# A change to a kernel

A Trainium2 kernel in Tile for eight cores. Each change is traced through the code before it is run; then its result is given, and at the end why.

## The inputs

From the reference program:

~~~python
D_MODEL = 2048
BATCH = 1
SEQ = 512
DEPTH = 1
MIX_W = D_MODEL
POOL_W = MIX_W // 4
POOL_WINDOWS = (2, 4, 8, 16)
POOL_GROUP = POOL_W // len(POOL_WINDOWS)
GLA_W = MIX_W // 4
GLA_HEADS = 4
GLA_DV = GLA_W // GLA_HEADS
GLA_DK = GLA_DV // 2
GLA_RANK = 16
GLA_GATE_NORM = 16.0
GLA_CHUNK = 64
NSA_W = MIX_W // 2
NSA_HEAD_DIM = 64
NSA_HEADS = NSA_W // NSA_HEAD_DIM
NSA_GROUPS = 4
NSA_KV_W = NSA_GROUPS * NSA_HEAD_DIM
CMP_BLOCK = 32
CMP_STRIDE = 16
CMP_HIDDEN = 256
SLC_BLOCK = 64
N_SELECT = 16
WINDOW = 512
NSA_QBLOCK = 32
FORCE_BONUS = 100.0
FFN_HIDDEN = -(-8 * D_MODEL // (3 * 256)) * 256
EPS = 1e-6
IN_SIZES = (
    POOL_W,
    GLA_HEADS * GLA_DK,
    GLA_HEADS * GLA_DK,
    GLA_W,
    GLA_W,
    GLA_RANK,
    NSA_W,
    NSA_KV_W, NSA_KV_W,
    NSA_KV_W, NSA_KV_W,
    NSA_KV_W, NSA_KV_W,
    NSA_HEADS * 3,
)
IN_W = sum(IN_SIZES)
kernel_name = 'hybrid_pool_gla_nsa_block'
_drawn_inputs = setup_float32
def setup_float32(seed: int = 0) -> dict:
    key = jax.random.key(0)
    ks = jax.random.split(key, 20)
    f32 = jnp.float32
    nrm = lambda k, shape, scale: jax.random.normal(k, shape, f32) * scale
    L, D = DEPTH, D_MODEL
    return {
        'x': nrm(ks[0], (BATCH, SEQ, D), 1.0),
        'c': nrm(ks[1], (BATCH, D), 1.0),
        'norm_mix_gain': 1.0 + nrm(ks[2], (L, D), 0.05),
        'norm_ffn_gain': 1.0 + nrm(ks[3], (L, D), 0.05),
        'w_mod': nrm(ks[4], (L, D, 6 * D), 0.5 * D ** -0.5),
        'b_mod': nrm(ks[5], (L, 6 * D), 0.02),
        'w_in': nrm(ks[6], (L, D, IN_W), D ** -0.5),
        'w_out': nrm(ks[7], (L, MIX_W, D), MIX_W ** -0.5),
        'pool_w': nrm(ks[8], (L, len(POOL_WINDOWS), POOL_GROUP, POOL_GROUP), POOL_GROUP ** -0.5),
        'pool_scale': 1.0 + nrm(ks[9], (L, POOL_W), 0.1),
        'gla_w_gk_up': nrm(ks[10], (L, GLA_RANK, GLA_HEADS * GLA_DK), GLA_RANK ** -0.5),
        'gla_b_gk': nrm(ks[11], (L, GLA_HEADS * GLA_DK), 0.02),
        'gla_norm_gain': 1.0 + nrm(ks[12], (L, GLA_DV), 0.05),
        'nsa_q_gain': 1.0 + nrm(ks[13], (L, NSA_HEAD_DIM), 0.05),
        'nsa_k_gain': 1.0 + nrm(ks[14], (L, 3, NSA_HEAD_DIM), 0.05),
        'nsa_cmp_pos': nrm(ks[15], (L, 2, CMP_BLOCK, NSA_HEAD_DIM), 0.02),
        'nsa_cmp_w1': nrm(ks[16], (L, 2, CMP_BLOCK * NSA_HEAD_DIM, CMP_HIDDEN), (CMP_BLOCK * NSA_HEAD_DIM) ** -0.5),
        'nsa_cmp_w2': nrm(ks[17], (L, 2, CMP_HIDDEN, NSA_HEAD_DIM), CMP_HIDDEN ** -0.5),
        'w_ffn_in': nrm(ks[18], (L, D, 2 * FFN_HIDDEN), D ** -0.5),
        'w_ffn_out': nrm(ks[19], (L, FFN_HIDDEN, D), FFN_HIDDEN ** -0.5),
    }
def setup_float32(seed=0):
    import zlib
    import numpy as np
    out = dict(_drawn_inputs(seed))
    spreads = {}
    factors = {'norm_mix_gain': 4.135,
     'norm_ffn_gain': 3.877,
     'pool_scale': 4.072,
     'gla_w_gk_up': 3.573,
     'gla_b_gk': 38.889,
     'gla_norm_gain': 8.0,
     'nsa_q_gain': 8.0,
     'nsa_k_gain': 8.0,
     'nsa_cmp_pos': 34.26}
    for name, (base, spread) in spreads.items():
        noise = np.random.default_rng([zlib.crc32(name.encode()), seed]).standard_normal(out[name].shape)
        drawn = base * np.exp(spread * noise) if base else spread * noise
        out[name] = jnp.asarray(drawn.astype(out[name].dtype))
    for name, factor in factors.items():
        out[name] = (out[name] * factor).astype(out[name].dtype)
    return out
def setup_inputs():
    return {k: jnp.asarray(v).astype(jnp.bfloat16) for k, v in setup_float32(0).items()}
~~~

## The kernel

This version passes the check below. Parts that the changes do not touch are left out, as marked.

~~~python
from contextlib import ExitStack
import ml_dtypes
import numpy as np
import concourse.bass as bass
import concourse.tile as tile
from concourse import mybir
BF = mybir.dt.bfloat16
F32 = mybir.dt.float32
ACT = mybir.ActivationFunctionType
ALU = mybir.AluOpType
AX = mybir.AxisListType
GROUPS = [list(range(8))]
NEG = -30000.0
EPS = 1e-6
ds = bass.ds
def input_shard_spec():
    ab = ("core_a", "core_b")
    all8 = ("core_a", "core_b", "hbm")
    return {
        "norm_mix_gain": (None, all8),
        "norm_ffn_gain": (None, all8),
        "w_out": (None, None, all8),
# ... lines 23 to 29 left out
def _tables():
    q = np.arange(128)
    ident = np.eye(128)
    mask_q = np.where(q[None, :] > q[:, None], NEG, 0.0)
    mask_k = mask_q.T.copy()
    blk = np.kron(np.eye(2), np.ones((64, 64)))
    j = np.arange(64)
    gmask = np.tile(np.where(j[:, None] <= j[None, :], 1.0, 0.0), (2, 1))
# ... lines 38 to 43 left out
    cmask_k[:32] = cm.T
    shared = np.concatenate([ident, mask_q, mask_k, blk, gmask, cmask_q, cmask_k], axis=1)
    krow = np.zeros((5, 544))
    krow[0] = 1.0
# ... lines 48 to 74 left out
def kernel(tc, ins, outs):
    with ExitStack() as ctx:
        _body(ctx, tc, tc.nc, ins, outs[0])
def _body(ctx, tc, nc, ins, out):
# ... lines 79 to 84 left out
    pid = nc.partition_id()
    grp = pid // 2
    par = pid % 2
    last_op = {}
    ordered = [False]
    def chain_on(engine, fn):
        def call(*args, **kw):
            i = fn(*args, **kw)
            if ordered[0] and engine in last_op:
                tc.add_manual_dep(
                    i.ins,
                    last_op[engine].ins.name,
                    mybir.DependencyInfo(mybir.DependencyClass.NoSync, mybir.DependencyReason.SCHED_ONLY),
                    reason="issue order",
                )
            last_op[engine] = i
            return i
        return call
    class Ordered:
        def __init__(self, engine, nm):
            self.engine, self.nm = engine, nm
        def __getattr__(self, name):
            return chain_on(self.nm, getattr(self.engine, name))
    act = chain_on("act", nc.scalar.activation)
    V = Ordered(nc.vector, "dve")
    G = nc.gpsimd
    PE = nc.tensor
    def sync_dep(later, earlier):
        tc.add_manual_dep(
            later.ins,
            earlier.ins.name,
            mybir.DependencyInfo(mybir.DependencyClass.Sync, mybir.DependencyReason.DATA),
            reason="issue order",
        )
    def after(later, earlier):
        tc.add_manual_dep(
            later.ins,
            earlier.ins.name,
            mybir.DependencyInfo(mybir.DependencyClass.NoSync, mybir.DependencyReason.SCHED_ONLY),
            reason="issue order",
        )
# ... lines 126 to 129 left out
    def psP(shape=(128, 512), dtype=F32):
        return psp.tile(list(shape), dtype, tag="pp", name="pp")
    def psG(shape=(128, 512), dtype=F32):
        return psg.tile(list(shape), dtype, tag="pg", name="pg")
    def psS(shape=(128, 512), dtype=F32):
        return pss.tile(list(shape), dtype, tag="ps", name="ps")
    last_pe = [None]
    strict = [False]
    def chained(i):
        if strict[0] and last_pe[0] is not None:
            after(i, last_pe[0])
        last_pe[0] = i
        return i
    def mm(*args, **kw):
        return chained(PE.matmul(*args, **kw))
    def tp(*args):
        return chained(PE.transpose(*args))
    def warm(n, psum=None):
        p = (psum or psP)()
        for _ in range(n):
            mm(p[:], lhsT=ident, rhs=shared[:, 0:512], start=True, stop=True)
    P = lambda shape, dt, name: persist.tile(shape, dt, name=name)
    shared = P([128, 1216], BF, "shared")
    ident = shared[:, 0:128]
    mask_q = shared[:, 128:256]
    mask_k = shared[:, 256:384]
    blk1 = shared[:, 384:512]
    gmask = shared[:, 512:576]
    cmask_q = shared[:, 576:704]
    cmask_k = shared[:, 704:1216]
# ... lines 160 to 181 left out
    rowA = row[:]
    prm = P([128, 16], F32, "prm")
    big = ctx.enter_context(tc.sbuf_pool(name="big", bufs=1))
    right = ExitStack()
    keep = ctx.enter_context(tc.sbuf_pool(name="keep", bufs=1, side="right"))
    proj = right.enter_context(tc.sbuf_pool(name="proj", bufs=1, side="right"))
    hT = proj.tile([128, 16, 512], BF, name="hT")
    wT = proj.tile([128, 16, 390], BF, name="wT")
    xo = proj.tile([128, 4, 256], BF, name="xo")
    wdp = ExitStack()
    wD = wdp.enter_context(tc.sbuf_pool(name="wd", bufs=1, side="right")).tile([128, 16, 592], BF, name="wD")
    wmA = keep.tile([128, 2, 16, 256], BF, name="wmA", tag="wma")
# ... lines 194 to 202 left out
    def send(dst, src, pattern):
        sem = next(sem_it)
        inc = c1.remote_dma_broadcast_einops(dst, src, remote_sem=sem, repeat=pattern)
        return lambda: c1.wait_inc(sem, inc, acquire=[dst])
    ep = persist
    x_sb = [big.tile([128, 2048], BF, name=f"x_sb{i}", offset=4096 * i) for i in range(4)]
    cc = ep.tile([128, 16], BF, name="cc")
    brow = ep.tile([8, 256], BF, name="brow")
    bcol = ep.tile([128, 2, 8], F32, name="bcol")
    sqj = [big.tile([128, 2048], BF, name=f"sqj{i}", offset=16384 + 4096 * i) for i in range(2)]
    ssx = ep.tile([128, 8], F32, name="ssx")
    modA = ep.tile([128, 8, 4], F32, name="modA")
    modc = ep.tile([128, 4], F32, name="modc")
    cs = ep.tile([128, 16], F32, name="cs")
    ct = ep.tile([128, 16], F32, name="ct")
# ... lines 218 to 224 left out
    def load_x(i):
        return nc.sync.dma_start(x_sb[i][:], ins["x"][0, i * 128 : (i + 1) * 128, :])
# ... lines 227 to 232 left out
    raw = keep.tile([128, 8], BF, name="raw")
    cw2 = keep.tile([128, 2, 2, 64], BF, name="cw2")
    gkup = keep.tile([128, 2, 64], BF, name="gkup")
    pw = keep.tile([128, 64], BF, name="pw")
    band = keep.tile([128, 3, 128], BF, name="band")
    posr = keep.tile([16, 2, 128], BF, name="posr")
# ... lines 239 to 244 left out
    G.dma_start(raw[0:64, 4:5], pcol(ins["gla_norm_gain"][:, :]))
    V.memset(prm[64:128, 2:3], 0.0)
    V.memset(prm[0:64, 8:9], 0.125)
    V.memset(prm[64:128, 8:9], 1.0)
    V.memset(prm[0:64, 9:10], 1.0 / 16)
    V.memset(prm[64:128, 9:10], -1.0 / 16)
    V.memset(eps_t[:], EPS)
    V.memset(one_t[:], 1.0)
    V.memset(ones_bf[:], 1.0)
    V.memset(zeros_bf[:], 0.0)
    V.memset(ones8[:], 1.0)
    V.tensor_copy(id32[:], ident)
    def log_sigmoid(dst, src, tmp):
        act(tmp, src, ACT.Abs)
        act(tmp, tmp, ACT.Exp, scale=-1.0)
        act(tmp, tmp, ACT.Ln, bias=one_t[0 : tmp.shape[0], :])
        V.scalar_tensor_tensor(dst, src, 0.0, tmp, op0=ALU.min, op1=ALU.subtract)
    log_sigmoid(cs[:], cc[:], ct[:])
    act(cs[:], cs[:], ACT.Exp)
    V.tensor_mul(csb[:], cs[:], cc[:])
    pb0 = psG((128, 2, 8), BF)
    for h in range(2):
        tp(pb0[:, h, :], brow[:, h * 128 : h * 128 + 128], ident[0:8, 0:8])
    V.tensor_copy(bcol[:], pb0[:])
    def x_stat(i):
        act(sqj[i % 2][:], x_sb[i][:], ACT.Square, accum_out=ssx[:, i : i + 1])
        act(ssx[:, 4 + i : 5 + i], ssx[:, i : i + 1], ACT.Ln, scale=1.0 / 2048, bias=eps_t[:])
        act(ssx[:, 4 + i : 5 + i], ssx[:, 4 + i : 5 + i], ACT.Exp, scale=-0.5)
    def x_scale(i):
        V.tensor_scalar(x_sb[i][:], x_sb[i][:], ssx[:, 4 + i : 5 + i], None, op0=ALU.mult)
    def x_half(i, hf, on_act=False):
        pt = (psS if hf else psP)((128, 8, 128), BF)
        for k in range(8):
            kk = hf * 8 + k
            tp(pt[:, k, :], x_sb[i][:, kk * 128 : (kk + 1) * 128], ident)
        dst = hT[:, hf * 8 : hf * 8 + 8, i * 128 : (i + 1) * 128]
        if on_act:
            act(dst, pt[:], ACT.Copy)
        else:
            V.tensor_copy(dst, pt[:])
    def x_modulate(t, ks, on_act=False):
        for k in ks:
            r, h = k // 2, k % 2
            v = hT[:, k, 256 * t : 256 * t + 256]
            if on_act:
                act(v, v, ACT.Identity, scale=modA[:, r, 2 + h : 3 + h], bias=modA[:, r, h : h + 1])
            else:
                V.tensor_scalar(v, v, modA[:, r, 2 + h : 3 + h], modA[:, r, h : h + 1], op0=ALU.mult, op1=ALU.add)
    strict[0] = ordered[0] = True
    x_stat(0)
    x_stat(1)
    pA = psG((128, 4))
    def mod_a(j):
        for h in range(2):
            for k in range(16):
                mm(pA[:, 2 * j + h : 2 * j + h + 1], lhsT=wmA[:, j, k, h * 128 : h * 128 + 128], rhs=csb[:, k : k + 1], start=(k == 0), stop=(k == 15))
    x_scale(0)
    x_half(0, 0)
    x_half(0, 1)
    mod_a(0)
    x_scale(1)
    x_half(1, 0)
    mod_a(1)
    V.tensor_tensor(modc.rearrange("p (j h) -> p j h", j=2), pA.rearrange("p (j h) -> p j h", j=2), bcol[:, :, 0:2].rearrange("p h j -> p j h"), op=ALU.add)
    V.scalar_tensor_tensor(modc[:, 2:4], modc[:, 2:4], 1.0, bcol[:, :, 6], op0=ALU.add, op1=ALU.mult)
    pr0 = psG((128, 128))
    tp(pr0[0:4, :], modc[:], id32[:])
    rowA_w = V.tensor_copy(rowA, pr0[0:4, :])
    got_a = send(gatA, rowA, "R q p -> S q R p")
    trig_a = c1.last_trigger
    x_half(1, 1)
    after(G.tensor_copy(prm[:, 3:4], raw[:, 3:4]), trig_a)
    got_a()
    after(G.dma_start(raw[64:128, 4:5], pcol(ins["pool_scale"][:, :])), trig_a)
    for r in range(2):
        after(G.dma_start(raw[64 * r : 64 * r + 64, 1:2], pcol(ins["nsa_k_gain"][0, r + 1 : r + 2, :])), trig_a)
        after(G.dma_start(raw[64 * r : 64 * r + 64, 0:1], pcol(ins["nsa_q_gain"][:, :])), trig_a)
    after(G.dma_start(raw[0:64, 2:3], pcol(ins["nsa_k_gain"][0, 0:1, :])), trig_a)
    after(G.dma_start(posr[:], ins["nsa_cmp_pos"][0].rearrange("v (j a) d -> j v (a d)", a=2)), trig_a)
    for kv in range(2):
        after(G.dma_start(cw2[:, kv], ins["nsa_cmp_w2"][0, kv].rearrange("(j p) h -> p j h", p=128)), trig_a)
    x_stat(2)
    x_stat(3)
    warm(2, psG)
    pm = psG((128, 8, 4))
    for r in range(8):
        tp(pm[:, r, :], gatA[:, r, :], id32[0:4, 0:4])
    V.tensor_copy(modA[:], pm[:])
    warm(4, psG)
    after(G.tensor_copy(prm[:, 0:2], raw[:, 0:2]), trig_a)
    after(G.tensor_copy(prm[0:64, 2:3], raw[0:64, 2:3]), trig_a)
    after(G.tensor_copy(prm[:, 4:5], raw[:, 4:5]), trig_a)
    G.tensor_scalar(prm[:, 0:1], prm[:, 0:1], 0.125, None, op0=ALU.mult)
    win = ins["w_in"][0].rearrange("(k p) n -> p k n", p=128)
    def wcol(dst, off, w, eng=nc.sync):
        return eng.dma_start(dst, win[:, :, ds(off, w)])
    cols = [
        (wD[:, :, 512:576], 1536 + pid * 64, 64),
        (wD[:, :, 576:592], 2048, 16),
        (wD[:, :, 384:448], 512 + grp * 64, 64),
        (wD[:, :, 448:512], 768 + grp * 64, 64),
        (wD[:, :, 256:320], 3088 + grp * 64, 64),
        (wD[:, :, 320:384], 3344 + grp * 64, 64),
        (wD[:, :, 128:192], 3600 + grp * 64, 64),
        (wD[:, :, 192:256], 4112 + grp * 64, 64),
        (wD[:, :, 0:128], 2064 + pid * 128, 128),
        (wT[:, :, 134:198], 1024 + pid * 64, 64),
        (wT[:, :, 198:262], 1088 + grp * 128 - par * 64, 64),
        (wT[:, :, 262:390], grp * 128, 128),
        (wT[:, :, 0:64], 3856 + grp * 64, 64),
        (wT[:, :, 64:128], 4368 + grp * 64, 64),
        (wT[:, :, 128:134], 4624 + pid * 6, 6),
    ]
    loads = [wcol(*c) for c in cols]
    sync_dep(loads[0], rowA_w)
    for a, b in zip([first[-1]] + loads, loads):
        after(b, a)
    cw1 = keep.tile([128, 2, 16, 256], BF, name="cw1", tag="wma")
    for kv in range(2):
        after(nc.sync.dma_start(cw1[:, kv], ins["nsa_cmp_w1"][0, kv].rearrange("(j p) h -> p j h", p=128)), loads[-1])
    wo = ins["w_out"][0]
    def load_wmb(j):
        nc.sync.dma_start(wmB[j], wmod[:, :, j + 2, ds(pid * 256, 256)])
    load_wmb(0)
    load_wmb(1)
    after(nc.sync.dma_start(wout[:, :, 0, :], wo[1024:2048].rearrange("(r p) n -> p r n", p=128)), loads[-1])
    after(nc.sync.dma_start(wout[0:64, :, 1, :], wo[512:1024].rearrange("(r p) n -> p r n", p=64)), loads[-1])
    after(nc.sync.dma_start(wout[64:128, :, 1, :], wo[0:512].rearrange("(r p) n -> p r n", p=64)), loads[-1])
    bmB = bcol
    wk = ExitStack()
    wp = wk.enter_context(tc.sbuf_pool(name="wp", bufs=1))
    W = lambda shape, dt, name, **kw: wp.tile(shape, dt, name=name, **kw)
    kaug = W([69, 1056], BF, "kaug")
    qaug = W([69, 3, 2, 512], BF, "qaug")
    after(G.dma_start(kaug[64:69, :], t_kr[:, :]), trig_a)
    after(G.dma_start(qaug[64:69], t_qr.rearrange("c r (b h t) -> c r b h t", b=3, h=2)[ds(pid, 1)].rearrange("o r b h t -> (o r) b h t")), trig_a)
    def proj_d(c0, w):
        p = psP()
        for k in range(16):
            mm(p[0:w, :], lhsT=wD[:, k, c0 : c0 + w], rhs=hT[:, k, :], start=(k == 0), stop=(k == 15))
        return p
    def proj_half(p, c0, w, t, ks=range(16)):
        cols = slice(256 * t, 256 * t + 256)
        for k in ks:
            mm(p[0:w, cols], lhsT=wD[:, k, c0 : c0 + w], rhs=hT[:, k, cols], start=(k == 0), stop=(k == 15))
    pgl, pqk = psP(), psP()
    x_modulate(0, range(4))
    x_scale(2)
    x_modulate(0, range(12, 16), True)
    x_modulate(0, range(4, 8))
    x_half(2, 0, True)
    x_half(2, 1)
    x_scale(3)
    proj_half(pgl, 512, 80, 0, range(8))
    x_modulate(0, range(8, 12))
    x_half(3, 0)
    x_half(3, 1, True)
    proj_half(pgl, 512, 80, 0, range(8, 16))
    proj_half(pqk, 384, 128, 0)
    for k in range(16):
        x_modulate(1, [k], k % 3 == 2)
    proj_half(pgl, 512, 80, 1)
    proj_half(pqk, 384, 128, 1)
    strict[0] = ordered[0] = False
    lowT = W([128, 512], BF, "lowT", tag="lt")
    glr = big.tile([64, 512], F32, name="glr", offset=40448)
    V.tensor_copy(lowT[64:80, :], pgl[64:80, :])
    V.tensor_copy(glr[:], pgl[0:64, :])
    pz = psG()
    mm(pz[:], lhsT=gkup[64:80].rearrange("p a b -> p (a b)"), rhs=lowT[64:80, :], start=True, stop=True)
    zz = W([128, 512], F32, "zz")
    ftmp = big.tile([128, 512], F32, name="ftmp", offset=42496)
    gsl = big.tile([64, 512], F32, name="gsl", offset=38400)
    V.tensor_scalar(zz[:], pz[:], prm[:, 3:4], None, op0=ALU.add)
    log_sigmoid(zz[:], zz[:], ftmp[:])
    vkv = W([128, 4, 2, 65], BF, "vkv")
    gvu = W([128, 4, 256], BF, "gvu")
    gatesr = W([128, 4, 6], F32, "gatesr")
    G.memset(vkv[:, :, :, 64:65], 1.0)
    rst = W([128, 512], BF, "rst")
    G.memset(rst[:], 1.0)
    G.memset(rst.rearrange("p (c t) -> p c t", t=64)[:, :, 0:1], 0.0)
    bcs = big.tile([128, 512], F32, name="bcs", offset=32768)
    V.tensor_tensor_scan(bcs[:], rst[:], zz[:], 0.0, op0=ALU.mult, op1=ALU.add)
    bv = bcs.rearrange("p (c t) -> p c t", t=64)
    dif = zz.rearrange("p (c t) -> p c t", t=64)
    V.tensor_tensor(dif, bv, bv[:, :, 31:32].to_broadcast([128, 8, 64]), op=ALU.subtract)
    V.tensor_scalar(zz[:], zz[:], 1280.0, -1280.0, op0=ALU.min, op1=ALU.max)
    act(zz[:], zz[:], ACT.Exp, scale=prm[:, 9:10])
    qk = W([128, 512], BF, "qk")
    V.scalar_tensor_tensor(qk[:], pqk[:], prm[:, 8:9], zz[:], op0=ALU.mult, op1=ALU.mult)
    kt0 = W([64, 512], BF, "kt0")
    V.tensor_copy(kt0[:], qk[64:128, :])
    alp = W([64, 8], F32, "alp")
    V.tensor_tensor(alp[:, 0:7], bv[0:64, 0:7, 63], bv[0:64, 0:7, 31], op=ALU.subtract)
    V.tensor_tensor(alp[:, 0:7], alp[:, 0:7], bv[0:64, 1:8, 31], op=ALU.add)
    act(alp[:, 0:7], alp[:, 0:7], ACT.Exp, scale=1.0 / 16)
    qh = W([64, 7, 64], BF, "qh")
    V.tensor_tensor(qh[:], qk[0:64, 64:512].rearrange("p (c t) -> p c t", t=64), alp[:, 0:7].unsqueeze(2).to_broadcast([64, 7, 64]), op=ALU.mult)
    def head_norm(p):
        sq = W([128, 512], BF, "sqo", bufs=2)
        act(sq[:], p[:], ACT.Square)
        p2 = psS()
        mm(p2[:], lhsT=blk1, rhs=sq[:], start=True, stop=True)
        r = W([128, 512], F32, "rr", bufs=2)
        act(r[:], p2[:], ACT.Ln, scale=1.0 / 64, bias=eps_t[:])
        act(r[:], r[:], ACT.Exp, scale=-0.5)
        return r
    att = ExitStack()
    pc = proj_d(256, 128)
    pk = proj_d(128, 128)
    pk_end = last_pe[0]
    ppos = psS((128, 2, 16), BF)
    for kv in range(2):
        after(tp(ppos[:, kv, :], posr[:, kv, :], ident[0:16, 0:16]), pk_end)
    posT = W([128, 2, 16], BF, "posT")
    V.tensor_copy(posT[:], ppos[:])
    bks = []
    for kv in range(2):
        sl = slice(64 * kv, 64 * kv + 64)
        two = big.tile([128, 512], BF, name=f"two{kv}", offset=24576 + 1024 * kv)
        V.memset(two[64:128, 511:512], 0.0)
        act(two[0:64, :], pc[sl, :], ACT.Copy)
        V.tensor_copy(two[64:128, 0:511], pc[sl, 1:512])
        bk = big.tile([128, 16, 31], BF, name=f"bk{kv}", offset=26624 + 1024 * kv)
        tv = two.rearrange("p (n j r) -> p r j n", j=8, r=2)[:, 0]
        for hf in range(2):
            V.tensor_tensor(bk[:, 8 * hf : 8 * hf + 8, :], tv[:, :, hf : hf + 31], posT[:, kv, 8 * hf : 8 * hf + 8].unsqueeze(2).to_broadcast([128, 8, 31]), op=ALU.add)
        bks.append(bk)
    r = head_norm(pk)
    for b in range(2):
        sl = slice(64 * b, 64 * b + 64)
        V.scalar_tensor_tensor(kaug[0:64, 32 + 512 * b : 544 + 512 * b], pk[sl, :], prm[sl, 1:2], r[sl, :], op0=ALU.mult, op1=ALU.mult)
    pq = proj_d(0, 128)
    r = head_norm(pq)
    for h in range(2):
        sl = slice(64 * h, 64 * h + 64)
        V.scalar_tensor_tensor(qaug[0:64, 0, h, :], pq[sl, :], prm[sl, 0:1], r[sl, :], op0=ALU.mult, op1=ALU.mult)
        for b in (1, 2):
            G.tensor_copy(qaug[0:64, b, h, :], qaug[0:64, 0, h, :])
    log_sigmoid(gsl[:], glr[:], ftmp[0:64, :])
    act(gsl[:], gsl[:], ACT.Exp)
    G.tensor_mul(gsl[:], gsl[:], glr[:])
    G.dma_start(xo[:], ins["x"][0].rearrange("(i p) d -> p i d", p=128)[:, :, ds(pid * 256, 256)])
    wdp.close()
    lp = att.enter_context(tc.sbuf_pool(name="att", bufs=1, reuse_waits="tile"))
    L = lambda shape, dt, name, **kw: lp.tile(shape, dt, name=name, **kw)
    tok_p = {}
    def tok(i, lo=0, hi=16):
        if lo == 0:
            tok_p[i] = psP()
        p = tok_p[i]
        for k in range(lo, hi):
            mm(p[:, 0:390], lhsT=hT[:, k, i * 128 : (i + 1) * 128], rhs=wT[:, k, :], start=(k == 0), stop=(k == 15))
        if hi < 16:
            return
        act(vkv[:, i, :, 0:64], p[:, 0:128].rearrange("p (b d) -> p b d", b=2), ACT.Copy)
        V.tensor_copy(gatesr[:, i, :], p[:, 128:134])
        V.tensor_copy(gvu[:, i, :], p[:, 134:390])
    def mod_b(j):
        pB = psG((128, 2))
        for h in range(2):
            for k in range(16):
                mm(pB[:, h : h + 1], lhsT=wmB[j][:, k, h * 128 : h * 128 + 128], rhs=csb[:, k : k + 1], start=(k == 0), stop=(k == 15))
        return V.tensor_tensor(modv[:, 2 * j : 2 * j + 2], pB[:], bmB[:, :, 2 + j], op=ALU.add)
    mx = W([128, 2, 3, 2, 2], BF, "mx")
    PT = [{}, {}]
    def pass1(t, b):
        q0 = 256 * t
        if b == 0:
            s = psS((128, 2, 2, 32))
            for h in range(2):
                for i in range(2):
                    qs = qaug[:, 0, h, q0 + 128 * i : q0 + 128 * i + 128]
                    mm(s[:, h, i, :], lhsT=qs, rhs=kaug[:, 0:32], start=True, stop=False)
                    mm(s[:, h, i, :], lhsT=ident, rhs=cmask_q[:, (2 * t + i) * 32 : (2 * t + i) * 32 + 32], start=False, stop=True)
            mf = W([128, 2, 2], F32, "mf", bufs=2)
            V.tensor_reduce(mf[:], s[:], axis=AX.X, op=ALU.max)
            V.tensor_scalar(mx[:, t, 0], mf[:], -15000.0, -1.0, op0=ALU.max, op1=ALU.mult)
        else:
            k0 = 32 + 512 * (b - 1)
            for h in range(2):
                for i in range(2):
                    n = 128 * (2 * t + i + 1)
                    s = psS()
                    qs = qaug[:, b, h, q0 + 128 * i : q0 + 128 * i + 128]
                    mm(s[:, 0:n], lhsT=qs, rhs=kaug[:, k0 : k0 + n], start=True, stop=False)
                    mm(s[:, n - 128 : n], lhsT=ident, rhs=mask_q, start=False, stop=True)
                    V.tensor_reduce(mx[:, t, b, h, i : i + 1], s[:, 0:n], axis=AX.X, op=ALU.max, negate=True)
    def mrow(t, b):
        q0 = 256 * t
        pmx = psS((128, 2, 2, 128))
        for h in range(2):
            for i in range(2):
                mm(pmx[64:65, h, i, :], lhsT=mx[:, t, b, h, i : i + 1], rhs=ident, start=True, stop=True)
        act(qaug[64:65, b, :, q0 : q0 + 256], pmx[64:65].rearrange("p h i q -> p h (i q)"), ACT.Copy)
    def pass2(t, b, heads=(0, 1)):
        q0 = 256 * t
        if b == 0:
            s = psP((128, 2, 256))
            for h in range(2):
                mm(s[0:32, h, :], lhsT=kaug[:, 0:32], rhs=qaug[:, 0, h, q0 : q0 + 256], start=True, stop=False)
                mm(s[0:32, h, :], lhsT=ident[:, 0:32], rhs=cmask_k[:, q0 : q0 + 256], start=False, stop=True)
            pp = L([32, 2, 256], BF, "ppc", bufs=2)
            act(pp[:], s[0:32], ACT.Exp)
            PT[t][0] = pp
            return
        k0 = 32 + 512 * (b - 1)
        for h in heads:
            for g in range(t + 1):
                s = psP()
                c0 = 0
                for k in (2 * g, 2 * g + 1):
                    lo = max(128 * k, q0)
                    n = q0 + 256 - lo
                    diag = 128 * k >= q0
                    mm(s[:, c0 : c0 + n], lhsT=kaug[:, k0 + 128 * k : k0 + 128 * k + 128], rhs=qaug[:, b, h, lo : lo + n], start=True, stop=not diag)
                    if diag:
                        mm(s[:, c0 : c0 + 128], lhsT=ident, rhs=mask_k, start=False, stop=True)
                    PT[t][b, h, k] = (c0, lo)
                    c0 += n
                pp = L([128, c0], BF, f"pp{t}{b}{h}{g}")
                act(pp[:], s[:, 0:c0], ACT.Exp)
                for k in (2 * g, 2 * g + 1):
                    PT[t][b, h, k] = (pp, *PT[t][b, h, k])
    def pv(i):
        t = i // 2
        q0 = 256 * t
        o = psS((128, 6, 65))
        for h in range(2):
            mm(o[:, 3 * h, :], lhsT=PT[t][0][:, h, i * 128 - q0 : i * 128 - q0 + 128], rhs=vcmp[:], start=True, stop=True)
        for h in range(2):
            for b in (1, 2):
                for k in range(i + 1):
                    pp, c0, lo = PT[t][b, h, k]
                    c = c0 + i * 128 - lo
                    mm(o[:, 3 * h + b, :], lhsT=pp[:, c : c + 128], rhs=vkv[:, k, b - 1, :], start=(k == 0), stop=(k == i))
        dn = L([128, 6], F32, "dn", bufs=2)
        V.tensor_scalar(dn[:], o[:, :, 64], 1e-30, None, op0=ALU.max)
        V.reciprocal(dn[:], dn[:])
        V.tensor_mul(dn[:], dn[:], gates[:, i, :])
        ob = L([128, 3, 2, 64], BF, "ob", bufs=4)
        V.tensor_tensor(ob.rearrange("p b h d -> p h b d"), o[:, :, 0:64].rearrange("p (h b) d -> p h b d", b=3), dn.rearrange("p (h b) -> p h b", b=3).unsqueeze(3).to_broadcast([128, 2, 3, 64]), op=ALU.mult)
        return ob
    def turn(i, ob):
        t = i // 2
        pt = psG((128, 128))
        for b in range(3):
            mm(pt[:], lhsT=ob[:, b].rearrange("p h d -> p (h d)"), rhs=ident, start=(b == 0), stop=(b == 2))
        act(mixN[t][:, (i % 2) * 128 : (i % 2) * 128 + 128], pt[:], ACT.Copy)
    def send_n(t):
        return send(mallN[t][:], mixN[t][:], "R p f -> S p R f")
    R = [None, None]
    po_t = {}
    sqs = {}
    def out_shared(t):
        q0 = 256 * t
        p = po_t[t] = [(psS if t else psP)((128, 256)) for _ in range(2)]
        for m in range(2):
            for r_ in range(8):
                mm(p[m][:], lhsT=wout[:, r_, 1, m * 128 : m * 128 + 128], rhs=mallG[t][:, r_, :], start=(r_ == 0), stop=False)
    def out_own(t):
        q0 = 256 * t
        p = po_t[t]
        sq = W([128, 512], BF, "sqo", bufs=2).rearrange("p (a q) -> p a q", a=2)
        for m in range(2):
            for r_ in range(8):
                mm(p[m][:], lhsT=wout[:, r_, 0, m * 128 : m * 128 + 128], rhs=mallN[t][:, r_, :], start=False, stop=(r_ == 7))
            V.scalar_tensor_tensor(x1[:, m, q0 : q0 + 256], p[m][:], modv[:, m : m + 1], xown[:, m, q0 : q0 + 256], op0=ALU.mult, op1=ALU.add)
            V.tensor_scalar(y[t][:, m, 0:256], x1[:, m, q0 : q0 + 256], modv[:, 4 + m : 5 + m], None, op0=ALU.mult)
        sqs[t] = sq
        for m in range(2):
# ... lines 617 to 620 left out
    def row_sums(t):
        p2 = psG((128, 256))
        for m in range(2):
            mm(p2[0:1, :], lhsT=ones_bf[:, 0:1], rhs=sqs[t][:, m, :], start=(m == 0), stop=(m == 1))
        act(ssr[t][:], p2[0:1, :], ACT.Copy)
        return send(ssg[t][:], ssr[t][:], "R o f -> S (R o) f")
    def rstd(t):
        pR = psG((128, 256))
        mm(pR[:], lhsT=ones8[:], rhs=ssg[t][:], start=True, stop=True)
        R[t] = lw.tile([128, 256], F32, name=f"R{t}")
        act(R[t][:], pR[:], ACT.Ln, scale=1.0 / 2048, bias=eps_t[:])
        act(R[t][:], R[t][:], ACT.Exp, scale=-0.5)
    osb = zz
    dT = W([128, 512], BF, "dT", tag="lt")
    wst = big.tile([64, 7, 128], F32, name="wst", offset=34816)
    wsb = W([64, 7, 128], BF, "wsb")
    def gla_u(i):
        for r_ in range(2):
            c = 2 * i + r_
            if c == 7:
                break
            b0 = 64 * r_
            u = psG((128, 128))
            mm(u[0:64, :], lhsT=ktm[b0 : b0 + 64, i, :], rhs=gvu[b0 : b0 + 64, i, 0:128], start=True, stop=True)
            if c == 0:
                V.tensor_copy(wst[:, 0, :], u[0:64, :])
            else:
                V.scalar_tensor_tensor(wst[:, c, :], wst[:, c - 1, :], alp[:, c - 1 : c], u[0:64, :], op0=ALU.mult, op1=ALU.add)
            act(wsb[:, c, :], wst[:, c, :], ACT.Copy)
    def gla_o(i):
        p = psG((128, 2, 128))
        mm(p[:, 0, :], lhsT=gvu[:, i, 0:128], rhs=at[:, i, :], start=True, stop=False)
        for c in (2 * i, 2 * i + 1):
            if c:
                mm(p[:, 0, 64 * (c % 2) : 64 * (c % 2) + 64], lhsT=wsb[:, c - 1, :], rhs=qh[:, c - 1, :], start=False, stop=(c % 2 == 1))
        mm(p[:, 1, :], lhsT=gvu[:, i, 128:256], rhs=band[:, 0 if i == 0 else 1, :], start=True, stop=(i == 0))
        if i:
            mm(p[:, 1, :], lhsT=gvu[:, i - 1, 128:256], rhs=band[:, 2, :], start=False, stop=True)
        sl = slice(i * 128, i * 128 + 128)
        act(osb[:, sl], p[:, 0, :], ACT.Copy)
        V.tensor_copy(dT[:, sl], p[:, 1, :])
    def gla_sq(t):
        sqo = W([128, 512], BF, "sqo", bufs=2)
        act(sqo[:, 0:256], osb[:, 256 * t : 256 * t + 256], ACT.Square)
        return sqo
    def gla_end(t, sqo):
        sl = slice(256 * t, 256 * t + 256)
        pr = psG((128, 2, 256))
        mm(pr[:, 0, :], lhsT=ones_bf[:], rhs=sqo[:, 0:256], start=True, stop=True)
        mm(pr[64:128, 1, :], lhsT=pw[:], rhs=dT[:, sl], start=True, stop=True)
        rr = W([128, 512], F32, "rr", bufs=2)
        act(rr[0:64, 0:256], pr[0:64, 0, :], ACT.Ln, scale=1.0 / 128, bias=eps_t[0:64, :])
        act(rr[0:64, 0:256], rr[0:64, 0:256], ACT.Exp, scale=-0.5)
        V.tensor_scalar(mixG[t][64:128, :], pr[64:128, 1, :], prm[64:128, 4:5], None, op0=ALU.mult)
        return rr
    def gla_fin(t, rr):
        sl = slice(256 * t, 256 * t + 256)
        V.tensor_mul(gsl[:, sl], gsl[:, sl], rr[0:64, 0:256])
        V.scalar_tensor_tensor(mixG[t][0:64, :], osb[0:64, sl], prm[0:64, 4:5], gsl[:, sl], op0=ALU.mult, op1=ALU.mult)
    gates = W([128, 4, 6], F32, "gates")
    gtmp = W([128, 4, 6], F32, "gtmp")
    def gate(t):
        sl = slice(2 * t, 2 * t + 2)
        log_sigmoid(gates[:, sl, :], gatesr[:, sl, :], gtmp[:, sl, :])
        act(gates[:, sl, :], gates[:, sl, :], ACT.Exp)
        if t == 0:
            for h in range(2):
                V.memset(gates[0:31, 0, 3 * h : 3 * h + 1], 0.0)
    def send_gl(t):
        return send(mallG[t][:], mixG[t][:], "R p f -> S p R f")
    strict[0] = ordered[0] = True
    filled = [0]
    def idle(n):
        i, k = divmod(filled[0], 16)
        assert k
        for _ in range(n):
            mm(tok_p[i + 1][:, 0:390], lhsT=zeros_bf[:], rhs=wT[:, 0, :], start=False, stop=False)
    def fill(n):
        while n > 0 and filled[0] < 48:
            i, k = divmod(filled[0], 16)
            take = min(n, 16 - k)
            tok(i + 1, k, k + take)
            filled[0] += take
            n -= take
    tok(0)
    ph = psS((128, 4, 32))
    for kv in range(2):
        for hf in range(2):
            for j in range(16):
                mm(ph[:, kv * 2 + hf, 0:31], lhsT=cw1[:, kv, j, hf * 128 : hf * 128 + 128], rhs=bks[kv][:, j, :], start=(j == 0), stop=(j == 15))
    hid = W([128, 4, 32], F32, "hid")
    htmp = W([128, 4, 32], F32, "htmp")
    hls = W([128, 4, 32], F32, "hls")
    hsb = W([128, 4, 32], BF, "hsb")
    c31 = slice(0, 31)
    V.tensor_copy(hid[:, :, c31], ph[:, :, c31])
    log_sigmoid(hls[:, :, c31], hid[:, :, c31], htmp[:, :, c31])
    act(hls[:, :, c31], hls[:, :, c31], ACT.Exp)
    V.tensor_mul(hsb[:, :, c31], hls[:, :, c31], hid[:, :, c31])
    pass1(0, 1)
    fill(2)
    pkv = psS((128, 2, 64))
    for kv in range(2):
        for hf in range(2):
            mm(pkv[0:31, kv, :], lhsT=hsb[:, kv * 2 + hf, c31], rhs=cw2[:, kv, hf, :], start=(hf == 0), stop=(hf == 1))
    vcmp = W([32, 65], BF, "vcmp")
    kcn = W([32, 64], BF, "kcn")
    ssc = W([32, 2], F32, "ssc")
    G.memset(vcmp[:], 0.0)
    G.memset(kcn[:], 0.0)
    V.tensor_copy(vcmp[0:31, 0:64], pkv[0:31, 1, :])
    G.memset(vcmp[:, 64:65], 1.0)
    act(htmp[0:31, 0:2, :].rearrange("p a b -> p (a b)"), pkv[0:31, 0, :], ACT.Square, accum_out=ssc[0:31, 0:1])
    act(ssc[0:31, 1:2], ssc[0:31, 0:1], ACT.Ln, scale=1.0 / 64, bias=eps_t[0:31, :])
    act(ssc[0:31, 1:2], ssc[0:31, 1:2], ACT.Exp, scale=-0.5)
    V.tensor_scalar(kcn[0:31, :], pkv[0:31, 0, :], ssc[0:31, 1:2], None, op0=ALU.mult)
    fill(2)
    mod_b(0)
    load_wmb(2)
    f1 = ins["w_ffn_in"][0].rearrange("(k p) n -> p k n", p=128)
    wfa = big.tile([128, 16, 256], BF, name="wfa", offset=0)
    wfb = big.tile([128, 16, 384], BF, name="wfb", offset=8192)
    wfg = big.tile([128, 16, 384], BF, name="wfg", offset=20480)
    flow = []
    def paced(dst, src):
        flow.append(nc.sync.dma_start(dst, src))
        if len(flow) > 2:
            sync_dep(flow[-1], flow[-3])
    def load_f1(dst, off, w):
        for hf in range(2):
            ks = slice(8 * hf, 8 * hf + 8)
            paced(dst[:, ks], f1[:, ks, ds(pid * 704 + off, w)])
    load_f1(wfa, 64, 256)
    fill(2)
    pass1(0, 2)
    fill(2)
    ptk = psG((128, 4, 64), BF)
    for i in range(4):
        tp(ptk[:, i, :], kt0[:, i * 128 : (i + 1) * 128], ident[0:64, 0:64])
    ktm = W([128, 4, 64], BF, "ktm")
    V.tensor_copy(ktm[:], ptk[:])
    pa = psG((128, 4, 64))
    for c in range(8):
        b0 = 64 * (c % 2)
        mm(pa[b0 : b0 + 64, c // 2, :], lhsT=kt0[:, c * 64 : c * 64 + 64], rhs=qk[0:64, c * 64 : c * 64 + 64], start=True, stop=True)
    at = W([128, 4, 128], BF, "at")
    G.memset(at[:], 0.0)
    for r_ in range(2):
        sl = slice(64 * r_, 64 * r_ + 64)
        V.tensor_tensor(at[sl, :, sl], pa[sl], gmask[sl].unsqueeze(1).to_broadcast([64, 4, 64]), op=ALU.mult)
    fill(3)
    ptc = psS((128, 32), BF)
    tp(ptc[0:64, :], kcn[:], ident[0:32, 0:32])
    V.tensor_scalar(kaug[0:64, 0:32], ptc[0:64, :], prm[0:64, 2:3], None, op0=ALU.mult)
    fill(2)
    mrow(0, 1)
    fill(2)
    pass1(0, 0)
    fill(2)
    gla_u(0)
    fill(2)
    mrow(0, 2)
    fill(2)
    gla_o(0)
    mod_b(1)
    load_wmb(3)
    fill(2)
    mrow(0, 0)
    pass2(0, 1)
    gate(0)
    fill(2)
    idle(1)
    gla_u(1)
    pass2(0, 2)
    idle(4)
    mod_b(2)
    fill(2)
    pass2(0, 0)
    idle(1)
    fill(2)
    gla_o(1)
    idle(1)
    fill(3)
    mod_end = mod_b(3)
    V.scalar_tensor_tensor(modv[:, 4:6], modv[:, 4:6], 1.0, bmB[:, :, 7], op0=ALU.add, op1=ALU.mult)
    o0 = pv(0)
    fill(1)
    rr0 = gla_end(0, gla_sq(0))
    o1 = pv(1)
    gla_fin(0, rr0)
    wg0 = send_gl(0)
    fill(4)
    turn(0, o0)
    fill(2)
    turn(1, o1)
    wn0 = send_n(0)
    trig_n0 = c1.last_trigger
    sync_dep(trig_n0, mod_end)
    ordered[0] = False
    fill(48)
    pt = psS((128, 2, 512), BF)
    for i in range(4):
        for a in range(2):
            tp(pt[:, a, i * 128 : (i + 1) * 128], xo[:, i, a * 128 : (a + 1) * 128], ident)
    V.tensor_copy(xown[:], pt[:])
    right.close()
    lw = ctx.enter_context(tc.sbuf_pool(name="lw", bufs=1, side="right", reuse_waits="tile"))
    wf2 = lw.tile([128, 6, 2048], BF, name="wf2")
    hh = [lw.tile([128, 6, 256], BF, name="hh0")]
    G.memset(wf2[64:128, 5, :], 0.0)
    G.memset(hh[0][64:128, 5, :], 0.0)
    load_f1(wfb[:, :, 64:384], 5632, 320)
    paced(wfb[:, :, 0:64], f1[:, :, ds(pid * 704, 64)])
    wfg_first = len(flow)
    load_f1(wfg, 320, 384)
    sync_dep(flow[wfg_first], trig_n0)
    def w1(m, k, g):
        if m == 5:
            return wfb[:, k, 0:128]
        if m < 2:
            c0 = 128 * m + 128 * g
            return (wfa, wfb)[g][:, k, c0 : c0 + 128]
        return (wfg, wfu)[g][:, k, 128 * m - 256 : 128 * m - 128]
    tail_rows = keep.tile([128, 4096], F32, name="tail_rows", tag="wma")
    x1t = tail_rows[:, 0:1024].rearrange("p (i d) -> p i d", i=4)
    gfB = tail_rows[:, 1024:1280]
    gfx = tail_rows[:, 1280:1536].rearrange("p (a d) -> p a d", a=2)
    for a in range(2):
        G.tensor_copy(gfx[:, a, :], modv[:, 6 + a : 7 + a].to_broadcast([128, 128]))
    def gate_rows():
        pgf = psP((128, 256))
        for a in range(2):
            mm(pgf[:, a * 128 : a * 128 + 128], lhsT=gfx[:, a, :], rhs=id32[:], start=True, stop=True)
        act(gfB, pgf[:], ACT.Copy)
    def resid(i):
        px = psG((128, 256))
        for a in range(2):
            tp(px[:, 128 * a : 128 * a + 128], x1[:, a, i * 128 : i * 128 + 128], id32[:])
        V.tensor_copy(x1t[:, i, :], px[:])
    bias = lw.tile([128, 12], F32, name="bias")
# ... lines 861 to 877 left out
    def ffn_mm(t, m):
        for _ in ffn_steps(t, m):
            pass
    def ffn_in(t, ms):
        for m in ms:
# ... lines 883 to 885 left out
            tg = lw.tile([128, 2, 256], F32, name="tg", bufs=2)
            gs = len(pg) if m < 5 else 1
            for g in range(gs):
                if t == 0:
                    V.tensor_copy(bias[:, 2 * m + g : 2 * m + g + 1], pg[g][:, 256:257])
                    V.tensor_tensor(tg[:, g, :], pg[g][:, 0:256], R[t][:], op=ALU.mult)
                elif gs == 1:
                    V.tensor_tensor(tg[:, 0, :], pg[0], R[t][:], op=ALU.mult)
            if m < 5:
                if t:
                    V.tensor_tensor(tg[:], p[:], R[t][:].unsqueeze(1).to_broadcast([128, 2, 256]), op=ALU.mult)
                act(tg[:, 0, :], tg[:, 0, :], ACT.Silu, bias=bias[:, 2 * m : 2 * m + 1])
                V.scalar_tensor_tensor(hh[t][:, m, :], tg[:, 1, :], bias[:, 2 * m + 1 : 2 * m + 2], tg[:, 0, :], op0=ALU.add, op1=ALU.mult)
            else:
                act(tg[0:64, 1, :], tg[64:128, 0, :], ACT.Identity, bias=bias[64:128, 10:11])
# ... lines 901 to 904 left out
    out_shared(0)
    pass1(1, 1)
    wn0()
    wy0 = out_own(0)
    gla_u(2)
    gate_rows()
    warm(2)
    mrow(1, 1)
    pass1(1, 0)
    gla_o(2)
    resid(0)
    warm(1)
    gla_u(3)
    pass1(1, 2)
    wy0()
    m0, m1 = ffn_steps(0, 0), ffn_steps(0, 1)
    next(m0)
    next(m0)
    pass2(1, 1, (0,))
    ws0 = row_sums(0)
    next(m0, None)
    mrow(1, 0)
    gate(1)
    pass2(1, 1, (1,))
    gla_o(3)
    sq1 = gla_sq(1)
    next(m1)
    next(m1)
    mrow(1, 2)
    wfu = big.tile([128, 16, 384], BF, name="wfu", offset=32768)
    load_f1(wfu, 5952, 384)
    for k in range(5):
        paced(wf2[:, k, :], f2[64 + 128 * k : 192 + 128 * k])
    paced(wf2[0:64, 5, :], f2[0:64])
    ordered[0] = True
    rr1 = gla_end(1, sq1)
    pass2(1, 2, (0,))
    gla_fin(1, rr1)
    wg1 = send_gl(1)
    ws0()
    next(m1, None)
    pass2(1, 2, (1,))
    rstd(0)
    pass2(1, 0)
    resid(1)
    ordered[0] = False
# ... lines 951 to 976 left out
    F = lambda shape, dt, name, **kw: fp.tile(shape, dt, name=name, **kw)
    rs = [fr.tile([128, 8, 256], BF, name=f"rs{i}") for i in range(4)]
# ... lines 979 to 983 left out
    def ffn_out(i):
        t, j = i // 2, i % 2
        for a in range(4):
            p = psP()
            for k in range(6):
                mm(p[:], lhsT=hh[t][:, k, j * 128 : j * 128 + 128], rhs=wf2[:, k, a * 512 : a * 512 + 512], start=(k == 0), stop=(k == 5))
            if a % 2:
                act(part[i][:, a * 512 : a * 512 + 512], p[:], ACT.Copy)
            else:
                V.tensor_copy(part[i][:, a * 512 : a * 512 + 512], p[:])
    c2 = None
    def open_tail():
        nonlocal c2
        c2 = ctx.enter_context(
            tc.collective(
                replica_groups=GROUPS,
                shared_outs=[a[:] for a in rs + fall],
                sems=8,
                stream="tail",
            )
        )
    def scatter(i):
        inc = c2.remote_dma_broadcast_einops(rs[i][:], part[i].rearrange("p (s d) -> p s d", s=8), remote_sem=c2.sems[i], rearrange="R p S d -> S p R d")
        c2.wait_inc(c2.sems[i], inc, acquire=[rs[i][:]])
        p = psG((128, 256))
        for r_ in range(8):
            mm(p[:], lhsT=ident, rhs=rs[i][:, r_, :], start=(r_ == 0), stop=(r_ == 7))
        tmp = F([128, 256], F32, "ftm", bufs=2)
        V.tensor_mul(tmp[:], p[:], gfB)
        return V.tensor_add(fin[i][:], tmp[:], x1t[:, i, :])
    def collect(i):
        inc = c2.remote_dma_broadcast_einops(fall[i][:], fin[i][:], remote_sem=c2.sems[4 + i], repeat="R p d -> S p R d")
        c2.wait_inc(c2.sems[4 + i], inc, acquire=[fall[i][:]])
        return c2.last_trigger
    def store(i):
        return nc.sync.dma_start(out[0, i * 128 : (i + 1) * 128, :], fall[i].rearrange("p r d -> p (r d)"))
# ... lines 1020 to 1041 left out
~~~

## The check

Each version is built for the chip and then run in the instruction-level simulator with its race detector on. The run must end, and the outputs must be finite and agree with the reference within bounds. A version can fail by a data race, a semaphore race, a deadlock, NaN or inf, wrong values, a read of memory that it has not written, or a refusal by the build. The simulator fills memory that was never written with NaN and refuses most reads of bytes that still belong to an earlier tile. Tile gives a tile its slot at its first write; tiles of one tag take their slots in the order in which the code first writes them, while other ready work may be reordered; a deadlock over slots is found when the kernel is built. The race detector takes semaphore waits and drains, with what follows from them, as order. Queue order serves between TensorE's matmuls and transposes, except in the row-tile case below; on another engine it does not order a compute instruction's write after an earlier compute instruction's read, whatever the distance. It also counts as data races, when nothing orders them, two engines on one PSUM bank and 32-partition quadrant, reads included; two matmuls from different row tiles of one tiling mode into one bank and quadrant; and two Pool instructions in which different Q7 cores both read or both write the same 16 partitions, the cores being counted from each operand's start partition. A wait on an engine's compute instruction covers its earlier compute instructions. Most reads of SBUF or PSUM bytes last written under another tensor's name are refused, padding included.

## Change 1, to the kernel above

~~~diff
--- before.py
+++ after.py
@@ -343,11 +343,11 @@
         (wD[:, :, 576:592], 2048, 16),
         (wD[:, :, 384:448], 512 + grp * 64, 64),
         (wD[:, :, 448:512], 768 + grp * 64, 64),
-        (wD[:, :, 256:320], 3088 + grp * 64, 64),
-        (wD[:, :, 320:384], 3344 + grp * 64, 64),
         (wD[:, :, 128:192], 3600 + grp * 64, 64),
         (wD[:, :, 192:256], 4112 + grp * 64, 64),
         (wD[:, :, 0:128], 2064 + pid * 128, 128),
+        (wD[:, :, 256:320], 3088 + grp * 64, 64),
+        (wD[:, :, 320:384], 3344 + grp * 64, 64),
         (wT[:, :, 134:198], 1024 + pid * 64, 64),
         (wT[:, :, 198:262], 1088 + grp * 128 - par * 64, 64),
         (wT[:, :, 262:390], grp * 128, 128),
@@ -451,8 +451,20 @@
         act(r[:], r[:], ACT.Exp, scale=-0.5)
         return r
     att = ExitStack()
+    pk = proj_d(128, 128)
+    pq = proj_d(0, 128)
+    r = head_norm(pk)
+    for b in range(2):
+        sl = slice(64 * b, 64 * b + 64)
+        V.scalar_tensor_tensor(kaug[0:64, 32 + 512 * b : 544 + 512 * b], pk[sl, :], prm[sl, 1:2], r[sl, :], op0=ALU.mult, op1=ALU.mult)
+    r = head_norm(pq)
+    for h in range(2):
+        sl = slice(64 * h, 64 * h + 64)
+        V.scalar_tensor_tensor(qaug[0:64, 0, h, :], pq[sl, :], prm[sl, 0:1], r[sl, :], op0=ALU.mult, op1=ALU.mult)
+    for b in (1, 2):
+        for h in range(2):
+            G.tensor_copy(qaug[0:64, b, h, :], qaug[0:64, 0, h, :])
     pc = proj_d(256, 128)
-    pk = proj_d(128, 128)
     pk_end = last_pe[0]
     ppos = psS((128, 2, 16), BF)
     for kv in range(2):
@@ -471,17 +483,6 @@
         for hf in range(2):
             V.tensor_tensor(bk[:, 8 * hf : 8 * hf + 8, :], tv[:, :, hf : hf + 31], posT[:, kv, 8 * hf : 8 * hf + 8].unsqueeze(2).to_broadcast([128, 8, 31]), op=ALU.add)
         bks.append(bk)
-    r = head_norm(pk)
-    for b in range(2):
-        sl = slice(64 * b, 64 * b + 64)
-        V.scalar_tensor_tensor(kaug[0:64, 32 + 512 * b : 544 + 512 * b], pk[sl, :], prm[sl, 1:2], r[sl, :], op0=ALU.mult, op1=ALU.mult)
-    pq = proj_d(0, 128)
-    r = head_norm(pq)
-    for h in range(2):
-        sl = slice(64 * h, 64 * h + 64)
-        V.scalar_tensor_tensor(qaug[0:64, 0, h, :], pq[sl, :], prm[sl, 0:1], r[sl, :], op0=ALU.mult, op1=ALU.mult)
-        for b in (1, 2):
-            G.tensor_copy(qaug[0:64, b, h, :], qaug[0:64, 0, h, :])
     log_sigmoid(gsl[:], glr[:], ftmp[0:64, :])
     act(gsl[:], gsl[:], ACT.Exp)
     G.tensor_mul(gsl[:], gsl[:], glr[:])
@@ -702,7 +703,24 @@
             tok(i + 1, k, k + take)
             filled[0] += take
             n -= take
-    tok(0)
+    tok(0, 0, 8)
+    pass1(0, 1)
+    ptk = psG((128, 4, 64), BF)
+    for i in range(4):
+        tp(ptk[:, i, :], kt0[:, i * 128 : (i + 1) * 128], ident[0:64, 0:64])
+    ktm = W([128, 4, 64], BF, "ktm")
+    V.tensor_copy(ktm[:], ptk[:])
+    pa = psG((128, 4, 64))
+    for c in range(8):
+        b0 = 64 * (c % 2)
+        mm(pa[b0 : b0 + 64, c // 2, :], lhsT=kt0[:, c * 64 : c * 64 + 64], rhs=qk[0:64, c * 64 : c * 64 + 64], start=True, stop=True)
+    at = W([128, 4, 128], BF, "at")
+    G.memset(at[:], 0.0)
+    for r_ in range(2):
+        sl = slice(64 * r_, 64 * r_ + 64)
+        V.tensor_tensor(at[sl, :, sl], pa[sl], gmask[sl].unsqueeze(1).to_broadcast([64, 4, 64]), op=ALU.mult)
+    tok(0, 8)
+    pass1(0, 2)
     ph = psS((128, 4, 32))
     for kv in range(2):
         for hf in range(2):
@@ -717,8 +735,12 @@
     log_sigmoid(hls[:, :, c31], hid[:, :, c31], htmp[:, :, c31])
     act(hls[:, :, c31], hls[:, :, c31], ACT.Exp)
     V.tensor_mul(hsb[:, :, c31], hls[:, :, c31], hid[:, :, c31])
-    pass1(0, 1)
     fill(2)
+    mrow(0, 1)
+    gla_u(0)
+    fill(2)
+    mrow(0, 2)
+    fill(3)
     pkv = psS((128, 2, 64))
     for kv in range(2):
         for hf in range(2):
@@ -751,56 +773,29 @@
             ks = slice(8 * hf, 8 * hf + 8)
             paced(dst[:, ks], f1[:, ks, ds(pid * 704 + off, w)])
     load_f1(wfa, 64, 256)
+    gla_o(0)
     fill(2)
-    pass1(0, 2)
+    pass2(0, 1)
     fill(2)
-    ptk = psG((128, 4, 64), BF)
-    for i in range(4):
-        tp(ptk[:, i, :], kt0[:, i * 128 : (i + 1) * 128], ident[0:64, 0:64])
-    ktm = W([128, 4, 64], BF, "ktm")
-    V.tensor_copy(ktm[:], ptk[:])
-    pa = psG((128, 4, 64))
-    for c in range(8):
-        b0 = 64 * (c % 2)
-        mm(pa[b0 : b0 + 64, c // 2, :], lhsT=kt0[:, c * 64 : c * 64 + 64], rhs=qk[0:64, c * 64 : c * 64 + 64], start=True, stop=True)
-    at = W([128, 4, 128], BF, "at")
-    G.memset(at[:], 0.0)
-    for r_ in range(2):
-        sl = slice(64 * r_, 64 * r_ + 64)
-        V.tensor_tensor(at[sl, :, sl], pa[sl], gmask[sl].unsqueeze(1).to_broadcast([64, 4, 64]), op=ALU.mult)
-    fill(3)
     ptc = psS((128, 32), BF)
     tp(ptc[0:64, :], kcn[:], ident[0:32, 0:32])
     V.tensor_scalar(kaug[0:64, 0:32], ptc[0:64, :], prm[0:64, 2:3], None, op0=ALU.mult)
     fill(2)
-    mrow(0, 1)
-    fill(2)
     pass1(0, 0)
-    fill(2)
-    gla_u(0)
-    fill(2)
-    mrow(0, 2)
-    fill(2)
-    gla_o(0)
+    fill(3)
+    gate(0)
+    gla_u(1)
     mod_b(1)
     load_wmb(3)
+    mrow(0, 0)
     fill(2)
-    mrow(0, 0)
-    pass2(0, 1)
-    gate(0)
+    pass2(0, 2)
     fill(2)
-    idle(1)
-    gla_u(1)
-    pass2(0, 2)
-    idle(4)
     mod_b(2)
+    gla_o(1)
     fill(2)
     pass2(0, 0)
-    idle(1)
-    fill(2)
-    gla_o(1)
-    idle(1)
-    fill(3)
+    fill(5)
     mod_end = mod_b(3)
     V.scalar_tensor_tensor(modv[:, 4:6], modv[:, 4:6], 1.0, bmB[:, :, 7], op0=ALU.add, op1=ALU.mult)
     o0 = pv(0)
~~~

### Trace

1. The hunks, in order.
 - Hunk 1: in `cols`, the two `wD[:, :, 256:384]` loads move behind the loads of columns 128:256 and 0:128. It touches the sync DMA order.
 - Hunk 2: `pk`, `pq`, both `head_norm` calls, the `kaug`/`qaug` writes and the G copies move ahead of `pc`. `pk_end` is now taken after `pc`. It touches tags `pp`, `ps`, `sqo`, `rr`.
 - Hunk 3: the removal that matches hunk 2.
 - Hunk 4: `tok(0)` splits into `tok(0, 0, 8)` and `tok(0, 8)`. `pass1(0, 1)`, `ptk`/`ktm`, and `pa`/`at` stand between the halves, and `pass1(0, 2)` follows. It touches tags `pp`, `ps`, `pg`.
 - Hunk 5: `mrow(0, 1)`, `gla_u(0)` and `mrow(0, 2)` move before `pkv`.
 - Hunk 6: the rest of the phase is reordered, every `idle` call is dropped and the fill counts change.

2. Hunk 1. The fifteen destination/source/width triples are the same set: 3088 still goes to 256:320, 3344 to 320:384, 3600 to 128:192, 4112 to 192:256 and 2064 to 0:128. The chain `for a, b in zip([first[-1]] + loads, loads): after(b, a)` is built from the list. `loads[0]` still carries `sync_dep(loads[0], rowA_w)`, and `loads[-1]` is still the six-column `wT` load. The columns are disjoint, so their order changes no bytes.

3. Hunk 2, slots of `pp`. Can three projections starve each other? First writes come in the order `pgl`, `pqk`, `pk`, `pq`, `pc`. The pool depth is left out, but `pgl` and `pqk` are both open at once in the passing code, so it is at least 2. With two slots, `pk` waits for a slot freed by `pgl`'s two copies, or by the `qk` read of `pqk`. Then `pq` takes the other, and `pc` waits for the readers of `pk`. Those are `act(sq[:], p[:], ACT.Square)` and the two `kaug` writes, which need `p2` from `psS` and the `rr` tile. None needs `pc`. `strict[0] = ordered[0] = False` holds here, so no chain puts `pc` ahead of the `head_norm` matmul. No cycle.

4. Hunk 2, values. `r = head_norm(pk)` is used by the `kaug` loop before `r = head_norm(pq)` rebinds it. Each of `sqo` and `rr` has `bufs=2` and is taken pk first, then pq, as earlier. The G copies run b outer and h inner: (1,0), (1,1), (2,0), (2,1). Each reads `qaug[0:64, 0, h, :]` after both DVE writes exist in the code. All operands start at partition 0, so one Q7 core serves the same 16 partitions in each. Rows 64:69 of `kaug` and `qaug` still come from the two G DMAs.

5. `pk_end`. It is `last_pe[0]` right after `proj_d(256, 128)`, hence the k=15 matmul of `pc`. The two `ppos` transposes are queued after it; they read `posr` and `ident`. The matmul itself needs none of `ppos`, `posT` or `bk`. The edge points backwards in code order, and here it forms no cycle.

6. Entering the strict region. `chained` ties the first `tok(0, 0, 8)` matmul to `last_pe[0]`, which is now the second `ppos` transpose rather than the `head_norm(pq)` matmul. Is the pq norm left unordered against `pass1`? `pass1(0, 1)` reads `qaug[:, 1, ...]`, a data dependency through the G copy, the DVE write, `r` and the norm matmul. Tile makes those waits. The slot side also holds: both `p2` tiles and `ppos` are first written before any `s` of `pass1`. The strict chain cannot claim their slots first.

7. Split `tok(0)`. Call 1 has lo=0, hi=16's place taken by 8: it sets `tok_p[0] = psP()`, issues k=0..7 with start at k=0, and leaves at `if hi < 16: return`. Call 2 has lo=8: the same `p`, k=8..15, stop at 15, then `vkv`, `gatesr` and `gvu` for i=0. Between them come starts in `s`, `ptk` and `pa`. Per the Trainium skill's PSUM page, `first_mm` clears bits only over its own 2 KiB bank and quadrants; in Tile two live tiles do not share a bank. The open sum keeps its bits. The result equals that of the unsplit call.

8. `ptk`, `pa`, `at` moved up. `kt0` and `qk` are written in the unordered part; `gmask` is in `shared`. `ktm` is read from `ptk` on DVE before anything that uses it. `at` gets `G.memset(at[:], 0.0)` and then the two masked writes. The matmuls of `pa` read rows 0:64 with outputs at 0 or 64, so the row tile is constant and only the column tile changes. Each c is a complete group. The off-diagonal zeros remain.

9. Row 64 of `qaug`. `pass1` contracts all 69 rows, so `mrow` must not overwrite row 64 before `pass1` of the same t, b. New order: pass1(0,1), pass1(0,2), mrow(0,1), mrow(0,2), pass2(0,1), pass1(0,0), mrow(0,0), pass2(0,2), pass2(0,0). For b=1, 2 and 0 the sequence is pass1, mrow, pass2 every time. `mx[:, 0, b]` is written before each `mrow` read.

10. The compressed branch. `pass1(0, 0)` reads `kaug[:, 0:32]`; its rows 0:64 are written from `ptc`, which follows `kcn`, both ahead of it. `bks` are complete before `ph`. `vcmp` precedes `pv(0)`.

11. The fill count. `fill(2)` gives 2, then 4 after `gla_u(0)`, 7 after `mrow(0, 2)`, 9 after `pkv` and the norm work, 11 after `gla_o(0)`, 13 after `pass2(0, 1)`, 15 after `ptc`, and 18 after `pass1(0, 0)`. Token tile 1 therefore completes at 16, before `gate(0)` reads `gatesr[:, 0:2]` and before `gla_u(1)` reads `gvu[:, 1]`. Later values are 20, 22, 24, 29, then 30 after `pv(0)`, 34, 36, and `fill(48)` ends at 48. `fill(3)` at 15 takes 1 for tile 1, then 2 for tile 2, with the loop slicing correctly. At `pv(1)` only `vkv` tiles 0 and 1 are needed.

12. `pp` slots in the strict part. `pass2(0, 1)` takes two short tiles while `tok_p[1]` is open at 11 of 16. `pass2(0, 2)` and `pass2(0, 0)` take three while `tok_p[2]` is open. The former code took all five beside an open `tok_p[2]`. One long holder plus one rotating slot suffices; every rotating tile is read by an ACT Exp that stands before the next conflicting item in the ACT chain.

13. GLA order. `gla_u(0)` has `ktm`, `gvu[:, 0]`, `alp` and writes `wst`, `wsb` 0 and 1. `gla_o(0)` reads `wsb[:, 0]`, `at[:, 0]`. `gla_u(1)` writes 2 and 3 from `wst[:, 1]`; `gla_o(1)` reads 1 and 2 after it. `osb` is `zz`, whose last earlier read is the `qk` product. `dT` shares tag `lt` with `lowT`, whose reader is the `pz` matmul. `wst` occupies 34816 to 38400 of `big`, between `bcs` (ending at 34816) and `gsl` (starting at 38400).

14. Modulation. The sequence is mod_b(0), load_wmb(2), mod_b(1), load_wmb(3), mod_b(2), mod_b(3), with `load_f1(wfa, ...)` still after `load_wmb(2)`. The allocation of `wmB` is left out, but each reload still follows the same reader. `mod_end` still feeds `sync_dep(trig_n0, mod_end)` afterwards.

15. Dropped `idle`. It added zero products into an open tile, so no value depended on it, and its `assert k` is no longer evaluated. `fill` remains the only advance of `filled`. Total space is unchanged, since no new tile or tag appears.

16. Weighing. No fault was found on any traced path. In the strict chains every producer stands before its consumer in code, so PE, ACT and DVE orders agree with one sequence. The riskiest new access is `gla_u(1)` with `gate(0)` at the early place, closed by `fill(3)` taking `filled` from 15 to 18. Next is row 64 of `qaug`, closed by the order in step 9. The remaining doubt is the hidden pool depths. The forecast is a pass.

Verdict before the run: it passes the check (chance of passing: 88 in 100).

### Result

The version passed the check.

## Why change 1 passed

A near version read memory that it had not written, or went out of bounds:

~~~text
concourse.bass_interp.WorkerFailure: Worker process crashed during simulation: 1 (exit code 1), 2 (exit code 1), 3 (exit code 1), 4 (exit code 1), 5 (exit code 1), 6 (exit code 1), 7 (exit code 1), 8 (exit code 1)
Worker 1 raised RuntimeError: Attempt to read data for sbuf tensor gatesr_568 (id: 72) accessed memory that's partially uninitialized
(The other workers' errors are in this exception's `raised`, and on stderr.)
~~~

From that version to this one:

~~~diff
--- before.py
+++ after.py
@@ -777,5 +777,4 @@
     fill(2)
     pass2(0, 1)
-    gate(0)
     fill(2)
     ptc = psS((128, 32), BF)
@@ -784,6 +783,7 @@
     fill(2)
     pass1(0, 0)
+    fill(3)
+    gate(0)
     gla_u(1)
-    fill(3)
     mod_b(1)
     load_wmb(3)
~~~

The easiest break is `gate(0)` and `gla_u(1)`, which moved earlier relative to the token sums. `gate(0)` reads `gatesr[:, 0:2, :]`, and tile 1 of that is written by `V.tensor_copy(gatesr[:, i, :], p[:, 128:134])`, which `tok(1, ...)` reaches only when `filled` gets to 16.

Here the fills before it are 2, 2, 3, 2, 2, 2, 2 = 15, and `fill(3)` after `pass1(0, 0)` carries the count to 18. The copies into `gatesr`, `vkv` and `gvu` for tile 1 therefore stand in the code before both readers.

In the near version `gate(0)` followed `pass2(0, 1)`, at 11 of 16. No earlier instruction wrote `gatesr[:, 1, :]`, so no dependency existed and the simulator stopped on `gatesr_568` as partially uninitialized. `gla_u(1)` stood there at 15, so `gvu[:, 1]` would likely have been unwritten too; the run ended before showing it. The deciding rule comes from the code and the message: a read traced before its write gets no wait for it.

On a chip. No chip run of this version is shown, and a pass in the simulator leaves that open.

The trace in hindsight. The forecast was right. Step 11 decided it, by counting `filled` to 15 and then 18 before `gate(0)`.

Step 12 holds where it says "The former code took all five beside an open `tok_p[2]`". In the former order `pass2(0, 1)` ran at 2+2+2+2+3+2+2+2+2+2+2 = 23, and `pass2(0, 2)` at 25, both with `tok_p[2]` open; `pass2(0, 0)` came after one more `fill(2)`, at 27, still short of 32. That makes all five, so the words hold.



Steps 3 and 12 rested on the unseen depth of `pp`, and step 14 on the unseen `wmB`; the pass settles both for the build and the simulator.

To carry over. When work is moved among partial fills of an accumulated tile, add up the fill counts before each moved reader and check that the fill which triggers the evacuation copy stands earlier in the code.
